# A change to a kernel

A Trainium2 kernel in Tile. Each change is traced through the code before it is run; then its result is given, and at the end why.

## The inputs

From the reference program:

~~~python
D_MODEL = 1024
BATCH = 1
SEQ = 256
DEPTH = 2
RNN_WIDTH = 1024
RNN_BLOCKS = 16
RNN_CONV = 4
LRU_C = 8.0
NSA_HEADS = 16
NSA_KV_HEADS = 4
HEAD_DIM = 64
GQA_REP = NSA_HEADS // NSA_KV_HEADS
CMP_BLOCK = 32
CMP_STRIDE = 16
CMP_HIDDEN = 128
SLC_BLOCK = 64
SLC_TOPK = 4
WINDOW = 256
Q_CHUNK = 64
FORCE_BONUS = 1.0e4
ROPE_THETA = 500000.0
ROPE_DIM = HEAD_DIM // 4
SC_WIDTH = D_MODEL
SC_CONV = 3
D_FF = 2816
FFN_CONV = 3
EPS = 1e-6
NEG = -1e30
AB_SPLITS = (RNN_WIDTH, RNN_WIDTH, NSA_HEADS * HEAD_DIM) + (NSA_KV_HEADS * HEAD_DIM,) * 6 + (3 * NSA_HEADS,)
AB_IN = sum(AB_SPLITS)
AB_MIX = RNN_WIDTH + NSA_HEADS * HEAD_DIM
GRID_W = 64
CTX_LEN = 256
MIX_W = D_MODEL
POOL_W = MIX_W // 2
POOL_GROUPS = 4
POOL_WINDOWS = (2, 4, 8, 16)
POOL_GC = POOL_W // POOL_GROUPS
MLA_HEADS = 8
QK_NOPE = 64
QK_ROPE = 32
V_HEAD = 64
Q_LORA = D_MODEL // 4
KV_LORA = D_MODEL // 4
IN_W = POOL_W + Q_LORA + KV_LORA + QK_ROPE
ROPE_AXIS = QK_ROPE // 2
ROPE_BASE = 10000.0
Q_BLOCK = 128
def setup_inputs(seed=0):
    out = dict(first_inputs(seed))
    for name, value in second_inputs(seed + 1).items():
        if name != "x":
            out[name + "_2"] = value
    return out
def setup_inputs(seed=0):
    import zlib
    import numpy as np
    out = dict(_drawn_inputs(seed))
    spreads = {}
    factors = {'norm_ffn_post': 3.023,
     'lru_b_r': 8.0,
     'lru_b_i': 6.581,
     'cmp_pe_k': 8.0,
     'cmp_pe_v': 7.321,
     'sc_conv_b': 5.784,
     'ffn_conv_b': 3.211,
     'ctx_2': 8.0,
     'c_ctx_2': 8.0,
     'ada_b_2': 3.625,
     'pool_scale_2': 50.67,
     'q_norm_2': 8.0,
     'q_up_2': 8.0,
     'kv_norm_2': 8.0,
     'kv_up_2': 5.479,
     'hy_conv_b_2': 8.0,
     'hy_fb1_2': 6.082,
     'hy_fb2_2': 5.454,
     'hy_fb3_2': 3.773,
     'hy_freq_2': 8.0}
    for name, (base, spread) in spreads.items():
        noise = np.random.default_rng([zlib.crc32(name.encode()), seed]).standard_normal(out[name].shape)
        drawn = base * np.exp(spread * noise) if base else spread * noise
        out[name] = __import__('jax').numpy.asarray(drawn.astype(out[name].dtype))
    for name, factor in factors.items():
        out[name] = (out[name] * factor).astype(out[name].dtype)
    return out
~~~

## The kernel

This version passes the check below. Parts that the changes do not touch are left out, as marked.

~~~python
import math
from contextlib import ExitStack, contextmanager, nullcontext
import numpy as np
import concourse.bass as bass
import concourse.bacc as bacc
import concourse.tile as tile
from concourse import mybir
from concourse.bass_utils import run_bass_kernel_spmd
F32 = mybir.dt.float32
F32R = mybir.dt.float32r
BF16 = mybir.dt.bfloat16
I32 = mybir.dt.int32
# ... lines 13 to 16 left out
T = 256
D = 1024
# ... lines 19 to 22 left out
TAIL = 4
# ... lines 24 to 29 stand in the diff
SPIN = {}
WIDE = {'mla': 1}
WSPLIT = {'ab': 2, 'ffn0': 2, 'sc': 2, 'mla': 1, 'ffn2': 2}
PIN = ()
EPIN = (mybir.EngineType.Activation, )
FFB = [(512 * i, 512) for i in range(5)] + [(2560, 256)]
NEG = -1.0e30
def shape_constants():
# ... lines 38 to 40 left out
    inv = (500000.0 ** (-np.arange(8) / 8.0)).astype(f)
# ... lines 42 to 59 left out
    inv = (10000.0 ** (-np.arange(0, 16, 2) / 16.0)).astype(f)
# ... lines 61 to 68 left out
    k["k_mc"], k["k_ms"], k["k_mrot"] = c.astype(f), s.astype(f), rot.astype(f)
    band = np.zeros((4, T, T))
    for g, win in enumerate((2, 4, 8, 16)):
        for q in range(T):
            lo, hi = max(q - win // 2, 0), min(q + win // 2, T)
# ... lines 74 to 90 stand in the diff
    ba = (bands * wa).astype(f).astype(np.float64)
    k["k_z"] = np.ascontiguousarray(np.concatenate([tt, np.cos(ba), -np.sin(ba)], axis=-1).astype(f).T)
    deltas = np.abs(np.linspace(math.log(1e-2) / 1.5, math.log(1e-2) / 0.3, D, dtype=f))
    dec = np.exp((-tt * deltas[None, :]).astype(f).astype(np.float64))
    r = np.zeros((128, 128 + 128 + 64 + 8))
# ... lines 96 to 109 left out
class Unit:
    def __init__(self, src, shape, pieces=(), run=None, weight=1, also=None, fine=False):
        self.src = src if isinstance(src, list) else [(slice(0, 128), src)]
        self.shape, self.pieces, self.run, self.weight, self.also, self.fine = shape, pieces, run, weight, also, fine
        self.v = self.home = None
class Kern:
    def __init__(self, ctx, tc, a):
        self.ctx, self.tc, self.nc, self.a = ctx, tc, tc.nc, a
# ... lines 118 to 124 left out
        self.ring = P("ring", 1)
        self.free = [(self.ring, f"u{i}") for i in range(RING)]
        self.more, self.upto, self.out = [], 0, []
        self.spl = P("spl", 1)
# ... lines 129 to 132 left out
        self.rows = D_("rows", 4)
        self.accp = D_("accp", 2)
        self.t8 = D_("t8", 1)
        self.sm = D_("sm", 2)
        self.vecs = D_("vecs", 4)
# ... lines 138 to 143 stand in the diff
        self.eps6 = self.const.tile([128, 1], F32, name="eps6")
# ... lines 145 to 147 left out
    def nm(self, s):
        self.n += 1
        return f"{s}{self.n}"
    def dma(self, out, src, eng=None):
# ... lines 152 to 155 left out
    def cload(self, name, shape, src=None, pool=None, eng=0):
        t = (pool or self.const).tile(shape, F32, name=self.nm(name))
        self.dma(t, self.a[name] if src is None else src, self.nc.scalar if eng == 0 else eng)
        return t
    def ps(self):
        return self.psp.tile([128, 512], F32, tag="ps", name=self.nm("ps"))
# ... lines 162 to 177 left out
    def in_order(self, *engines, behind=True):
        bb = self.nc.cur_bb.bb.instructions
        n = len(bb)
        yield
        bb, E = self.nc.cur_bb.bb.instructions, mybir.EngineType
        for e in engines or (E.PE, E.Activation, E.DVE):
            prev = next((i for i in reversed(bb[:n]) if i.engine == e), None) if behind else None
            for i in bb[n:]:
                if i.engine == e:
                    if prev is not None:
                        self.tc.add_manual_dep(i, prev.name, mybir.DependencyInfo(mybir.DependencyClass.NoSync, mybir.DependencyReason.DATA), reason="order")
                    prev = i
    def pinned(self, what):
        return self.in_order(mybir.EngineType.Activation, mybir.EngineType.DVE) if what in PIN else nullcontext()
    def add(self, units, mods=(), lo=0.08, hi=0.85):
        mods, at = list(mods), 0.0
# ... lines 194 to 200 left out
    def start(self):
        for i, u in enumerate(self.stream):
            u.at = i
            if u.run is not None or not u.pieces:
                self.order.append((u, None, True))
# ... lines 206 to 214 stand in the diff
            slots = self.more if self.more and self.nl < self.upto else self.free
# ... lines 216 to 236 left out
    def freed(self, u=None):
        slots, slot = (u or self.out.pop(0)).home
        slots.append(slot)
        self.load()
    def widen_split(self, stack, n, upto):
        pool = stack.enter_context(self.tc.tile_pool(name=self.nm("wides"), bufs=1, reuse_waits="tile"))
        self.smore, self.supto = [(pool, f"x{i}") for i in range(n)], upto
        self.ahead()
    def widen_tail(self):
        n, upto = self.tail
        if n:
            self.widen_split(self.stage, n, upto)
    def ahead(self, split=True, most=10 ** 6):
        while self.ns < len(self.order) and most and self.ns != self.limit:
            u, p, last = self.order[self.ns]
            if u.v is None:
                return
            if u.run is not None:
                self.mods(1)
                continue
            elif p is not None:
                slots = self.smore if self.smore and u.at < self.supto else self.sfree
                if not split or not slots:
                    return
                view, shape = p
                slot = slots.pop(0)
                with self.pinned("split"):
                    op = self.split(view(u.v), shape, *slot)
                op.home = slots, slot
                most -= 1
                self.order[self.ns] = (u, op, last)
                if last:
                    self.freed(u)
            self.ns += 1
# ... lines 271 to 276 left out
    def mods(self, n):
        while n and self.ns < len(self.order) and self.order[self.ns][0].run is not None and self.order[self.ns][0].v is not None:
            u = self.order[self.ns][0]
            with self.pinned("mods"):
                u.run(u.v)
# ... lines 282 to 287 stand in the diff
            self.nt += 1
        assert self.nt < self.ns
        op = self.order[self.nt][1]
        self.order[self.nt] = None
# ... lines 292 to 295 left out
        for _ in range(n):
# ... lines 297 to 301 left out
        for _ in range(n):
# ... lines 303 to 305 left out
    def raw(self):
# ... lines 307 to 314 left out
    def blk(self, w, c0, n, how="T"):
# ... lines 316 to 318 left out
        view = {"T": lambda v: v.rearrange("p j (q c) -> p j q c", c=128),
                "N": lambda v: v}[how]
        shape = [jp, n] if how == "N" else [jp, q, 128]
        return [Unit(wv[:, j:j + jn, c0:c0 + n], [jn, n], [(lambda v, b=b: view(v[:, b:b + jp, :]), shape) for b in (0, jp)])
                for j in range(0, 8, jn)]
    def rowu(self, w):
        pc = [(lambda v, i=i: v[:, i, :], [D]) for i in range(2)]
        return [Unit(w[:, i:i + 2, :], [2, D], pc) for i in range(0, w.shape[1], 2)]
    def chunk(self, w, c, vecs, fin, bias=None, mul=None, pool=None, fast=False):
# ... lines 328 to 338 stand in the diff
                            nc.vector.tensor_scalar(acc, v[:, j, :], sc, None, op0=ALU.mult)
                        elif fast and j0 + j == 7:
                            for sl in (slice(0, 512), slice(512, 1024)):
# ... lines 342 to 348 stand in the diff
                    self.fin.append((len(vecs), lambda: fin(*st.pop("acc"), *([st["g"]] if bias is not None else []))))
            return go
        def also():
            st["b"] = self.vecs.tile([128, D], F32, tag="brow", name=self.nm("b"), bufs=1)[0:1]
# ... lines 353 to 357 left out
    def flush(self, keep=0):
        while sum(n for n, _ in self.fin) > keep:
            self.fin.pop(0)[1]()
    def acc_cols(self, acc, bias, name, fast=False, then=lambda t, sl: None):
# ... lines 362 to 374 left out
        for h, ps in enumerate(self.transposed(acc)):
# ... lines 376 to 389 left out
        return bass.AP(tensor=src1d.tensor, offset=src1d.offset, ap=[[0, 128], [1, D]])
    def rowb(self, src1d, pool=None, tag="row", **kw):
        t = (pool or self.rows).tile([128, D], F32, tag=tag, name=self.nm("row"), **kw)
        self.nc.scalar.dma_start(t, self.bcast(src1d))
        return t
    def params(self, *items, func=None, eng=None):
        n = sum(s.shape[0] for it in items for s in it[1:])
        rows = self.vecs.tile([128, 128], F32, tag="prow", name=self.nm("prow"))[:n]
        group, r = {"rows": rows, "n": n, "func": func}, 0
        for name, *srcs in items:
            r0 = r
            for src in srcs:
                self.dma(rows[r:r + src.shape[0], :], src, eng)
                r += src.shape[0]
            self.par[name] = (group, r0, r - r0)
    def col(self, name):
        group, r, n = self.par[name]
        if "cols" not in group:
            ps = self.ps()
            self.nc.tensor.matmul(ps[:, :group["n"]], group["rows"], self.ident[:group["n"], :group["n"]], start=True, stop=True)
            group["cols"] = t = self.const.tile([128, group["n"]], F32, name=self.nm("pcol"))
            if group["func"] is None:
                self.nc.vector.tensor_copy(t, ps[:, :group["n"]])
            else:
                self.nc.scalar.activation(t, ps[:, :group["n"]], group["func"])
        return group["cols"][:, r:r + n]
    def preload(self, func):
        t = self.tn(1)
        self.tc.keep_in_program_order(self.nc.scalar.activation(t, self.eps6, func))
# ... lines 419 to 424 left out
        acc = self.tn(1)
# ... lines 426 to 443 left out
        fs = [self.sm.tile([128, 4, 128], F32, tag="pn", name=self.nm("hf")) for _ in range(2)]
# ... lines 445 to 468 left out
        o = self.sm.tile([128, D], F32, tag="xn", name=self.nm("xn"))
# ... lines 470 to 475 left out
    def defer(self, *steps):
        self.later.append(list(steps))
# ... lines 478 to 486 left out
    def drain(self):
        while self.later:
            self.step()
    def halves(self, ops, n, hT, pss):
        jp = 8 // len(ops)
        def go(m, ks):
            for k in ks:
                for j in range(jp):
                    jj = k * jp + j
                    self.mm(pss[m][:, :n], hT.v(lambda t: t[:, jj, m * 128:(m + 1) * 128]), ops[k].v(lambda t: t[:, j]), jj == 0, jj == 7)
# ... lines 497 to 511 left out
        rows = []
        for m, _ in enumerate(self.halves(ops, n, hT, pss)):
            r = self.sm.tile([128, 512], F32, tag="pn", name=self.nm("r"))[:, :n]
# ... lines 515 to 538 left out
        for i, ps in enumerate(pss):
# ... lines 540 to 553 left out
    def out_rows(self, acts, pss, first, last, tail=0):
        def go(i, m, act, w, hs=(0, 1)):
            for h in hs:
                self.mm(pss[m][h], act.v(lambda t: t[:, m * 128:(m + 1) * 128]), w.v(lambda t: t[:, h * 512:(h + 1) * 512]),
                        first and i == 0, last and i == len(acts) - 1)
        n = len(acts) - tail
        for i, w in enumerate(self.pieces(n)):
            act = acts[i]()
            for m in range(2):
                go(i, m, act, w)
        if tail:
            ws = [self.take() for _ in range(tail)]
            ops = [acts[n + i]() for i in range(tail)]
            with self.in_order(mybir.EngineType.PE):
                for m in range(2):
                    for h in range(2):
                        for i in range(tail):
                            go(n + i, m, ops[i], ws[i], (h,))
# ... lines 572 to 576 left out
                    t = self.sm.tile([128, 2, 2, T], F32R, tag="xn", name=self.nm("act"))
# ... lines 578 to 584 left out
    def post_rms(self, xs, pss, G, norm=True):
        nc = self.nc
        hs = [slice(0, 512), slice(512, 1024)]
# ... lines 588 to 603 left out
                o = self.sm.tile([128, D], F32, tag="xn", name=self.nm("xn"))
# ... lines 605 to 662 left out
    def ffn(self, hT, sp, conv, early=None):
        nc = self.nc
        acc = None
        nb = len(FFB)
        S = [{} for _ in FFB]
# ... lines 668 to 679 left out
                y = self.sm.tile([128, 2, T], F32, tag="pn", name=self.nm("cv"))
# ... lines 681 to 735 left out
        cw, cb = self.col("sc_conv_w").rearrange("p (k q) -> p k q", k=3), self.col("sc_conv_b")
# ... lines 737 to 756 left out
        for k, ev in enumerate((ev_cg, ev_v, ev_bg)):
# ... lines 758 to 761 left out
        acc = self.acc4()
        self.widen_tail()
        self.out_rows([lambda q=q: Op(h=yh[:, q, :], l=yl[:, q, :]) for q in range(8)], acc, True, True, TAIL)
        return acc
    def rope_T(self, out, raw, rot, C, S, n, w, b0=0):
        nc = self.nc
        ps = self.ps()
# ... lines 769 to 771 left out
        pv = ps[pr, :n * w].rearrange("p (n t) -> p n t", n=n)
        cb = C[:, None, :].to_broadcast([p, n, w])
        sb = S[:, None, :].to_broadcast([p, n, w])
        t = self.sm.tile([128, 512], F32, tag="pn", name=self.nm("rp"))
        tv = t[pr, :n * w].rearrange("p (n t) -> p n t", n=n)
        nc.vector.tensor_tensor(tv, pv, sb, op=ALU.mult)
        nc.vector.tensor_tensor(out, raw, cb, op=ALU.mult)
# ... lines 779 to 797 left out
        def first():
            self.params(("lru", *lru))
# ... lines 800 to 832 left out
        self.half = sp.tile([128, 16], F32, name="lhalf")
        nc.vector.tensor_scalar(self.half, pc[:, 40:56], 0.5, None, op0=ALU.mult)
        return pc, r, bd
    def mixer_ab(self, hT, sp, lru_stack, lp):
# ... lines 837 to 842 left out
        gates = sp.tile([128, 2, 48], F32, name="gates")
# ... lines 844 to 891 left out
        cp = cst.enter_context(tc.tile_pool(name=self.nm("cmp"), bufs=1))
        perow, w2 = self.cmpc
        C, S, rot = self.abc
        def compress(which, ps):
            kc2 = cp.tile([128, 5, 128], F32, tag="kc2", name=self.nm("kc2"), bufs=2)
            hid = cp.tile([128, 121], F32, tag="hid", name=self.nm("hid"))
# ... lines 898 to 945 left out
        def kpair(br):
            def ev(q0, n, ps):
                raw = self.sm.tile([128, 2, T], F32, tag="xn", name=self.nm("kraw"))
# ... lines 949 to 967 left out
        nc.vector.tensor_scalar(gates, gates, 0.5, 0.5, op0=ALU.mult, op1=ALU.add)
# ... lines 969 to 971 left out
            g = self.sm.tile([128, 512], F32, tag="pn", name=self.nm("g"))
# ... lines 973 to 978 left out
        self.drain()
        cst.close()
# ... lines 981 to 992 stand in the diff
        cm = sp.tile([128, 2, 15], F32, name="cm")
# ... lines 994 to 996 left out
        mkf = self.sm.tile([128, 128], F32, tag="diag", name="mkf", bufs=1)
# ... lines 998 to 1003 left out
    def compressed(self, m, p, qT, kcmp, gates):
        nc = self.nc
        cm, co, _, _ = self.masks
        mx, sm = self.tn(16), self.tn(16)
        bc = lambda t: t[:, :, None].to_broadcast([128, 16, 15])
        ps = self.ps()
# ... lines 1010 to 1015 left out
        nc.vector.tensor_reduce(sm, p, axis=AX.X, op=ALU.add)
# ... lines 1017 to 1019 left out
        nc.vector.tensor_tensor(p, p, bc(sm), op=ALU.mult)
    def nsa(self, qr, kk, vv, pc, vcmp, gates):
        nc, a = self.nc, self.a
        _, _, mk, idb = self.masks
        with self.tc.tile_pool(name=self.nm("nsa"), bufs=1) as ap:
# ... lines 1025 to 1027 left out
            def where(h):
                i, s, g = h // 2, h % 2, h // 4
                return i, s, g, kk[(g + s) % 2][s * 64:s * 64 + 64, g // 2]
# ... lines 1031 to 1050 left out
            def transposes(n):
                i, s, g, _ = where(n)
# ... lines 1053 to 1061 left out
                t = self.sm.tile([128, 2, 384], F32, tag="xn", name=self.nm("pT"))
# ... lines 1063 to 1069 left out
            def values(n):
                i, s, g, _ = where(n)
# ... lines 1072 to 1079 left out
                    nc.tensor.matmul(o[:, 128:256], v[:, 1, :], t[:, b, 256:384], start=False, stop=b == 1)
# ... lines 1081 to 1089 stand in the diff
                    transposes(n - 1)
# ... lines 1091 to 1158 left out
        x = self.sm.tile([128, 2, 256], F32, tag="pn", name=self.nm("lat"))
# ... lines 1160 to 1201 left out
        def first():
            self.flush()
            self.ctxT = self.to_hT(cx, md["A_c"], md["B_c"])
# ... lines 1205 to 1208 left out
    def pool_mla(self, hT, sp):
        nc, a = self.nc, self.a
        kT, kvT, ku = self.kT, self.kvT, self.ku
        C, S, rot = self.mc
        yT = sp.tile([128, 8, T], F32, name="yT")
        qlT = self.sm.tile([128, 2, T], F32, tag="xn", name="qlT")
        pn = self.sm.tile([128, 2, 512], F32, tag="xn", name="pn")
# ... lines 1216 to 1241 left out
            d = self.sm.tile([128, 512], F32, tag="pn", name=self.nm("d"))
# ... lines 1243 to 1273 left out
            t = self.sm.tile([128, 4, T], F32, tag="xn", name=self.nm("pT"))
# ... lines 1275 to 1299 left out
        for _ in range(4):
# ... lines 1301 to 1305 left out
        acc = self.acc4()
        self.out_rows(self.pair_ops(yT, 8), acc, True, True, TAIL)
        return acc
    def hy_units(self):
# ... lines 1310 to 1316 stand in the diff
            rows += self.rowu(wo[q0 * 128:(q0 + 4) * 128, :].rearrange("(q p) n -> p q n", p=128))
        return x1 + v + raw + x0 + rows
# ... lines 1319 to 1341 stand in the diff
            y = self.sm.tile([128, 512], F32, tag="pn", name=self.nm("hc"))
            for e in range(n):
                p, o = ps[:, e * T:(e + 1) * T], y[:, e * T:(e + 1) * T]
                q = 8 * sec + q0 + e
                nc.scalar.activation(o, p, AF.Identity, bias=cb[:, q:q + 1], scale=cw[:, 1, q:q + 1])
# ... lines 1347 to 1351 left out
        def ev_x1(q0, n, ps):
            nc.scalar.copy(vx[:, q0:q0 + n, :], pairs(conv(1, q0, n, ps), n))
        def ev_v(q0, n, ps):
            v = vx[:, q0:q0 + n, :]
            nc.vector.tensor_tensor(v, v, pairs(conv(2, q0, n, ps), n), op=ALU.mult)
        def ev_x0(q0, n, ps):
# ... lines 1358 to 1381 stand in the diff
            hs[h] = [self.sm.tile([128, 2, 512], F32, tag="xn", name=self.nm("hs")) for _ in range(2)]
            for m in range(2):
                s, d = hs[h][0][:, m, :], hs[h][1][:, m, :]
# ... lines 1385 to 1392 stand in the diff
                nc.vector.tensor_tensor(t, pss[1], dec[:, m, cs], op=ALU.mult)
                if m == 0:
                    nc.vector.memset(t[0:1, :], 0.0)
                nc.vector.tensor_tensor(d, s, t, op=ALU.subtract)
                nc.vector.tensor_tensor(s, s, t, op=ALU.add)
        def spectrum_k(h):
            K[h] = k = sp.tile([128, 5, 512], F32, tag="K", name=self.nm("K"))
# ... lines 1400 to 1430 stand in the diff
                nc.vector.tensor_tensor(y[:, f, :], pr, kr, op=ALU.mult)
                nc.vector.tensor_tensor(y[:, f, :], y[:, f, :], t, op=ALU.subtract)
                t = self.sm.tile([128, 512], F32, tag="pn", name=self.nm("pn"))
                nc.vector.tensor_tensor(t, pr, ki, op=ALU.mult)
# ... lines 1435 to 1458 stand in the diff
        spectrum_k(0)
        product(0)
        taps(1)
        block(ev_x0, 1)
        inverse(0)
        v_rows(1)
        spectrum_k(1)
        product(1)
        acc = self.acc4()
        acts = self.pair_ops(vx, 8)
        self.out_rows(acts[:4], acc, True, False)
        inverse(1)
        for _ in range(3):
            self.freed()
# ... lines 1473 to 1490 left out
    def moe(self, xs, md, gb, post):
# ... lines 1492 to 1494 left out
        one = self.ctx.enter_context(tc.tile_pool(name="mone", bufs=1, side="right", reuse_waits="tile"))
        kc = self.cload("k_moe", [128, 328], pool=one)
        slots, eids = kc[:, 0:128], kc[:, 320:328]
# ... lines 1498 to 1506 left out
        ps = self.ps()
# ... lines 1508 to 1516 left out
            t = self.sm.tile([128, 8, 128], F32, tag="xn", name=self.nm("zT"))
# ... lines 1518 to 1524 left out
        def route(m, pl):
# ... lines 1526 to 1542 left out
            def gates():
# ... lines 1544 to 1553 left out
        with self.in_order():
# ... lines 1555 to 1563 left out
            gates = [route(0, l0)]
            l1 = logits(1, b1)
            self.preload(AF.Exp)
            if post:
                self.done(TAIL, False)
            self.ahead(most=3)
            gates.append(route(1, l1))
# ... lines 1571 to 1592 stand in the diff
            nc.vector.tensor_scalar(over, ps[:, 0:8], 128.5, None, op0=ALU.is_gt)
            gt = f32(one, [8, 8], "gt")
            nc.vector.tensor_tensor(gt, over[:, None, :].to_broadcast([128, 8, 8]), below, op=ALU.mult)
            nc.vector.tensor_reduce(ork, gt, axis=AX.X, op=ALU.add)
# ... lines 1597 to 1603 stand in the diff
                    for m in range(2):
                        nc.vector.tensor_tensor(tmp, src[:, m, :], oh, op=ALU.mult)
# ... lines 1606 to 1615 stand in the diff
                S = got["S"] = f32(wk, [2, 128], "S", bufs=1)
                for m in range(2):
                    nc.vector.tensor_scalar(S[:, m, :], slots, pcol(m), None, op0=ALU.is_equal)
                got["x"] = x = f32(wk, [8, 128], "raw", bufs=1)
                got["st"] = wk.tile([128, 2, 128], F32R, tag="ST", name=self.nm("ST"))
                pss = [self.ps(), self.ps()]
                for m in range(2):
                    for j in range(8):
                        i = j % 4
                        nc.tensor.matmul(pss[j // 4][:, i * 128:(i + 1) * 128], xs[m][:, j * 128:(j + 1) * 128], S[:, m, :], start=m == 0 and i == 0, stop=m == 1 and i == 3)
                for f in meanwhile:
                    f()
                for j in range(8):
                    p = pss[j // 4][:, j % 4 * 128:j % 4 * 128 + 128]
                    if both and j > 3:
                        nc.vector.tensor_scalar(x[:, j, :], p, A[:, j:j + 1], B[:, j:j + 1], op0=ALU.mult, op1=ALU.add)
                    else:
                        nc.scalar.activation(x[:, j, :], p, AF.Identity, scale=A[:, j:j + 1], bias=B[:, j:j + 1])
                if not both:
                    slots_T()
# ... lines 1636 to 1697 left out
        def experts(pcols, gcols, meanwhile=(), then=()):
# ... lines 1699 to 1733 left out
                f()
# ... lines 1735 to 1741 stand in the diff
            dyn = lambda w: [w[bass.ds(ev, 1), :, :].rearrange("o k n -> (o k) n")]
            self.stream = self.moe_units(dyn(wg), dyn(wu), dyn(wd), [0])
            self.order, self.nl, self.ns, self.nt, self.upto = [], 0, 0, 0, len(self.stream)
# ... lines 1745 to 1769 left out
def body(ctx, tc, a, stages):
    K = Kern(ctx, tc, a)
# ... lines 1772 to 1774 left out
    rows = lambda v: v.rearrange({1: "(r p) -> r p", 2: "k (r p) -> (k r) p", 3: "l k (r p) -> (l k r) p"}[len(v.shape)], p=128)
# ... lines 1776 to 1779 left out
    def params(n):
        names = set(K.par)
        if n == 0:
            if has("mla", "ffn2", "hy", "moe"):
                K.params(("c_2", rows(a["c_2"])), ("c_ctx", rows(a["c_ctx_2"])), func=AF.Silu)
            if has("ffn0"):
                K.params(("conv0", rows(a["ffn_conv_w"][0]), rows(a["ffn_conv_b"][0])))
            if has("sc"):
                K.params(*[(n, rows(a[n][0])) for n in ("sc_conv_w", "sc_conv_b")])
        else:
            if has("ffn1"):
                K.params(("conv1", rows(a["ffn_conv_w"][1]), rows(a["ffn_conv_b"][1])))
            if has("mla", "ffn2", "hy", "moe"):
# ... lines 1793 to 1799 stand in the diff
        K.params(("c", rows(a["c"])), func=AF.Silu)
    place = PLACE or {"ab0": [(0, 0), (0, 1)], "ab": [(0, 2), (0, 3), (0, 4)], "ffn0": [(0, 5), (1, 0), (1, 1), (1, 2), (1, 3)],
             "sc": [(1, 4)], "ffn1": [(2, 0), (2, 1), (1, 5), (2, 2)],
             "mla": [(2, 3), (2, 4)], "ffn2": [(2, 5), (3, 0), (3, 1), (3, 2), (3, 3)], "hy": [(3, 4), (3, 5)], "moe": []}
# ... lines 1804 to 1806 left out
    first = next(s for s in STAGES if s in stages)
# ... lines 1808 to 1820 left out
    for s in STAGES:
        if s not in stages:
            continue
        more = []
        if s == "ab":
            u, more = K.ab_units()
# ... lines 1827 to 1849 left out
    ident = K.cload("k_ident", [128, 130])
    K.ident, K.two = ident[:, :128], ident[:30, 128:130]
    K.preload(AF.Silu)
    xs = []
# ... lines 1854 to 1866 left out
    if "ab" not in stages:
        K.drain()
    stack = lambda: ExitStack()
# ... lines 1870 to 1872 left out
        K.stage, K.tail = ExitStack(), (WSPLIT.get(s, 0), ends[s])
# ... lines 1874 to 1908 left out
        K.rest = lambda: K.affine_hT(hT, 1, K.transposed(x1), A, B)
# ... lines 1910 to 1913 left out
        rows = K.ln_rows(l, k)
# ... lines 1915 to 1917 left out
        sp = open_stage("ab")
# ... lines 1919 to 1929 left out
        sp = open_stage("ffn0")
# ... lines 1931 to 1936 left out
        sp = open_stage("sc")
# ... lines 1938 to 1946 left out
            t = K.sm.tile([128, D], F32, tag="xn", name=K.nm("ctx"))
# ... lines 1948 to 1952 left out
        sp = open_stage("ffn1")
# ... lines 1954 to 1966 left out
    if "mla" in stages:
        K.drain()
        sp = open_stage("mla")
# ... lines 1970 to 1972 left out
            acc = K.pool_mla(hT, sp)
# ... lines 1974 to 1996 stand in the diff
        K.flush()
        K.drain()
        K.moe(xs, md[3], gb, post)
# ... lines 2000 to 2017 left out
STAGES = ("ab", "ffn0", "sc", "ffn1", "mla", "ffn2", "hy", "moe")
# ... lines 2019 to 2028 left out
~~~

## The check

Each version is built for the chip and then run in the instruction-level simulator with its race detector on. The run must end, and the outputs must be finite and agree with the reference within bounds. A version can fail by a data race, a semaphore race, a deadlock, NaN or inf, wrong values, a read of memory that it has not written, or a refusal by the build. The simulator fills memory that was never written with NaN and refuses most reads of bytes that still belong to an earlier tile. Tile gives a tile its slot at its first write; tiles of one tag take their slots in the order in which the code first writes them, while other ready work may be reordered; a deadlock over slots is found when the kernel is built.

## Change 1, to the kernel above

~~~diff
--- before.py
+++ after.py
@@ -24,6 +24,8 @@
 MRING = 7
 MSPLIT = 0
 STEP2 = 1
+HS = 2
+LATE = 1
 ABK = 16
 PLACE = None
 BEHIND = 0
@@ -74,17 +76,19 @@
             band[g, lo:hi, q] = 1.0 / (hi - lo)
             band[g, q, q] -= 1.0
     k["k_band"] = band.astype(f)
-    fr = np.arange(T)
-    ph = 2 * np.pi * ((t[:, None] * fr[None, :]) % 512) / 512
+    fr = np.concatenate([np.arange(0, T, 2), np.arange(1, T, 2)])
+    w = 2 * np.pi / 512
+    ph = w * (t[:, None] * fr[None, :] % 512)
     alt = np.where(t % 2 == 0, 1.0, -1.0)
-    C, S0 = np.cos(ph), -np.sin(ph)
-    S0[:, 0] = 0.0
-    S1 = S0.copy(); S1[:, 0] = alt
     k["k_alt"] = alt.reshape(T, 1).astype(f)
-    Gr = np.cos(ph.T) * np.where(fr == 0, 1.0, 2.0)[:, None] / 512
-    Gi = -np.sin(ph.T) * 2.0 / 512
-    Gi[0] = alt / 512
-    k["k_four"] = np.concatenate([C, S1, Gr, Gi]).astype(f)
+    half = w * ((2 * t[:128, None] + 1) * fr[None, :] % 1024) / 2
+    fwd = np.stack([np.cos(half), -np.sin(half)])
+    inv = np.where(fr == 0, 1.0, 2.0)[None, :, None] / 512 * fwd.transpose(0, 2, 1)
+    fwd[1, :, 0] = alt[:128]
+    inv[1, 0] = alt[:128] / 512
+    fwd = fwd.reshape(2, 128, 2, 128).transpose(2, 1, 0, 3).reshape(256, 256)
+    inv = inv.reshape(2, 2, 128, 128)
+    k["k_four"] = np.concatenate([np.cos(ph), -np.sin(ph), fwd, np.concatenate([inv[0, 0], inv[1, 1]], 1), np.concatenate([inv[0, 1], inv[1, 0]], 1)]).astype(f)
     tt = np.linspace(0.0, 1.0, T, dtype=f)[:, None]
     wa = (f(2.0 * math.pi / T) * t.astype(f))[:, None]
     bands = np.linspace(1e-4, 15, 16, dtype=f)[None, :]
@@ -138,6 +142,7 @@
         self.n = 0
         self.stream, self.order, self.fin, self.later, self.par = [], [], [], [], {}
         self.at, self.rest, self.between, self.limit, self.loading = {}, None, None, None, True
+        self.odd = 0
         self.nl = self.ns = self.nt = 0
         self.onesb = self.const.tile([128, 128], F32, name="onesb")
         nc.gpsimd.memset(self.onesb, 1.0)
@@ -206,9 +211,9 @@
             else:
                 self.order += [(u, p, k == len(u.pieces) - 1) for k, p in enumerate(u.pieces)]
         self.load()
-    def widen(self, stack, n, upto):
-        pool = stack.enter_context(self.tc.tile_pool(name=self.nm("wide"), bufs=1, reuse_waits="tile"))
-        self.more, self.upto = [(pool, f"v{i}") for i in range(n)], upto
+    def widen(self, stack, n, upto, late=0):
+        pools = [stack.enter_context(self.tc.tile_pool(name=self.nm("wide"), bufs=1, reuse_waits="tile")) for _ in range(n)]
+        self.more, self.upto = [(p, "v") for p in pools[late:] + pools[:late]], upto
         self.load()
     def load(self):
         while self.loading and self.nl < len(self.stream):
@@ -282,6 +287,16 @@
             self.freed(u)
             self.ns += 1
             n -= 1
+    def half_mod(self):
+        if self.ns < len(self.order):
+            u = self.order[self.ns][0]
+            if u.run is not None and u.v is not None:
+                with self.in_order(mybir.EngineType.DVE):
+                    u.run(u.v, (self.odd,))
+                if self.odd:
+                    self.freed(u)
+                    self.ns += 1
+                self.odd = 1 - self.odd
     def take(self):
         self.ahead()
         while self.order[self.nt][0].run is not None:
@@ -328,11 +343,11 @@
         nc, wv = self.nc, w.rearrange("(j p) n -> p j n", p=128)
         st = {}
         def run(j0):
-            def go(v):
-                if j0 == 0:
+            def go(v, js=(0, 1)):
+                if j0 == 0 and 0 in js:
                     self.flush(keep=2 - len(vecs))
                     st["acc"] = [self.accp.tile([128, D], F32, tag="acc", name=self.nm("acc")) for _ in vecs]
-                for j in range(2):
+                for j in js:
                     for s, acc in zip(vecs, st["acc"]):
                         sc = self.col(s)[:, j0 + j:j0 + j + 1]
                         if j0 + j == 0:
@@ -342,7 +357,7 @@
                                 self.last = nc.vector.scalar_tensor_tensor(acc[:, sl], v[:, j, sl], sc, acc[:, sl], op0=ALU.mult, op1=ALU.add)
                         else:
                             self.last = nc.vector.scalar_tensor_tensor(acc, v[:, j, :], sc, acc, op0=ALU.mult, op1=ALU.add)
-                if j0 == 6:
+                if j0 == 6 and 1 in js:
                     if bias is not None:
                         acc = st["acc"][0]
                         nc.gpsimd.tensor_tensor(acc[0:1, :], acc[0:1, :], st["b"], op=ALU.add)
@@ -981,12 +996,15 @@
         oT = self.nsa(qr, kk, vv, pc, vcmp, gates)
         lru_stack.close()
         self.limit = None
-        self.flush()
+        if self.odd:
+            self.half_mod()
         self.preload(AF.Sqrt)
         self.widen_tail()
         acc = self.acc4()
         acts = self.pair_ops(hsc, 8) + self.pair_ops(oT, 8)
-        self.out_rows(acts, acc, True, True, TAIL)
+        self.out_rows(acts[:8], acc, True, False)
+        self.flush()
+        self.out_rows(acts[8:], acc, False, True, TAIL)
         return acc
     def nsa_masks(self, sp):
         nc, a = self.nc, self.a
@@ -1081,9 +1099,7 @@
                 if s == 1:
                     nc.vector.tensor_copy(oT[:, i, :], po.pop(i)[:, 0:T])
             for n in range(18):
-                if n % 2:
-                    with self.in_order(mybir.EngineType.DVE):
-                        self.mods(1)
+                self.half_mod()
                 if n < 16:
                     scores(n)
                 if 1 <= n < 17:
@@ -1310,7 +1326,9 @@
         a = self.a
         w, wo = a["hy_in_w_2"][0], a["hy_out_w_2"][0]
         x0, x1, v = (self.blk(w, c, 512) + self.blk(w, c + 512, 512) for c in (0, 1024, 2048))
-        raw = [Unit([(slice(0, 64), a["hy_fout_2"][0])], [2048]), Unit(a["k_dec"].rearrange("(m p) c -> p m c", p=128), [2, 1024]),
+        skip = a["hy_skip_2"][0]
+        skip = bass.AP(tensor=skip.tensor, offset=skip.offset, ap=[[D, 1], [0, 2], [1, D]])
+        raw = [Unit([(slice(0, 64), a["hy_fout_2"][0].rearrange("k (s n) -> k s n", s=2)), (slice(64, 65), skip)], [2, 1024]), Unit(a["k_dec"].rearrange("(m p) c -> p m c", p=128), [2, 1024]),
                Unit(a["k_four"].rearrange("(g p) n -> p g n", p=128), [8, 256])]
         rows = []
         for q0 in (0, 4):
@@ -1319,23 +1337,48 @@
     def hy_setup(self, sp):
         nc, a = self.nc, self.a
         w1 = sp.tile([64, 3, 64], F32, name="fw")
-        nc.scalar.dma_start(w1[:33, 0, :], a["hy_fw1_2"][0])
-        nc.scalar.dma_start(w1[:, 1, :], a["hy_fw2_2"][0])
-        nc.scalar.dma_start(w1[:, 2, :], a["hy_fw3_2"][0])
         fb = sp.tile([64, 4], F32, name="fb")
-        for i, n in enumerate(("hy_fb1_2", "hy_fb2_2", "hy_fb3_2", "hy_freq_2")):
-            nc.scalar.dma_start(fb[:, i:i + 1], a[n][0].rearrange("(p o) -> p o", o=1))
-        for i in range(3):
-            nc.vector.tensor_tensor(fb[:, i:i + 1], fb[:, i:i + 1], fb[:, 3:4], op=ALU.mult)
-        z = self.cload("k_z", [33, T], pool=sp)
-        w = self.col("hy")
-        cw, cb, sk = w[:, 0:72].rearrange("p (k q) -> p k q", k=3), w[:, 72:96], w[:, 96:104]
         alt = sp.tile([128, 2, 1], F32, name="alt")
-        nc.scalar.dma_start(alt, a["k_alt"].rearrange("(m p) o -> p m o", p=128))
-        self.hy = w1, fb, z, cw, cb, sk, alt
+        z = sp.tile([33, T], F32, name="z")
+        last = sp.tile([65, T], F32, name="fl")
+        c1 = 6.28125
+        c2 = float((np.float32(2 * math.pi - c1).view(np.uint32) & np.uint32(0xFFFFF000)).view(np.float32))
+        c3 = 2 * math.pi - c1 - c2
+        hid = [z]
+        def load():
+            eng = nc.scalar
+            eng.dma_start(w1[:33, 0, :], a["hy_fw1_2"][0])
+            eng.dma_start(w1[:, 1, :], a["hy_fw2_2"][0])
+            eng.dma_start(w1[:, 2, :], a["hy_fw3_2"][0])
+            for i, n in enumerate(("hy_fb1_2", "hy_fb2_2", "hy_fb3_2", "hy_freq_2")):
+                eng.dma_start(fb[:, i:i + 1], a[n][0].rearrange("(p o) -> p o", o=1))
+            eng.dma_start(z, a["k_z"])
+            eng.dma_start(alt, a["k_alt"].rearrange("(m p) o -> p m o", p=128))
+        def first():
+            for i in range(3):
+                nc.vector.tensor_tensor(fb[:, i:i + 1], fb[:, i:i + 1], fb[:, 3:4], op=ALU.mult)
+            nc.vector.memset(last[64:65, :], 0.0)
+            nc.vector.memset(last[64:65, 0:1], 1.0)
+            w = self.col("hy")
+            self.hy = hid, w[:, 0:72].rearrange("p (k q) -> p k q", k=3), w[:, 72:96], alt
+        def layer(i):
+            x = hid[-1]
+            ps = self.ps()
+            nc.tensor.matmul(ps[:64, :T], w1[:x.shape[0], i, :], x, start=True, stop=True)
+            y = last[0:64] if i == 2 else sp.tile([64, T], F32, tag="fy", name=self.nm("fy"), bufs=2)
+            k = sp.tile([64, T], F32, tag="fk", name=self.nm("fk"))
+            nc.vector.tensor_scalar(y, ps[:64, :T], fb[:, 3:4], fb[:, i:i + 1], op0=ALU.mult, op1=ALU.add)
+            nc.vector.tensor_scalar(k, y, 1.0 / (2 * math.pi), 12582912.0, op0=ALU.mult, op1=ALU.add)
+            nc.vector.tensor_scalar(k, k, 12582912.0, None, op0=ALU.subtract)
+            for c in (c1, c2, c3):
+                nc.vector.scalar_tensor_tensor(y, k, -c, y, op0=ALU.mult, op1=ALU.add)
+            nc.vector.tensor_scalar(y, y, 3.1415925, -3.1415925, op0=ALU.min, op1=ALU.max)
+            nc.scalar.activation(y, y, AF.Sin)
+            hid.append(last if i == 2 else y)
+        return load, first, lambda: layer(0), lambda: layer(1), lambda: layer(2)
     def hyena(self, hT, sp):
         nc, a = self.nc, self.a
-        w1, fb, z, cw, cb, sk, alt = self.hy
+        hid, cw, cb, alt = self.hy
         vx = sp.tile([128, 8, T], F32, name="vx")
         x0 = sp.tile([128, 8, T], F32, name="x0")
         def conv(sec, q0, n, ps):
@@ -1358,24 +1401,6 @@
             nc.scalar.copy(x0[:, q0:q0 + n, :], pairs(conv(0, q0, n, ps), n))
         def block(ev, h, **kw):
             self.proj_T(4, hT, lambda q0, n, ps: ev(4 * h + q0, n, ps), **kw)
-        c1 = 6.28125
-        c2 = float((np.float32(2 * math.pi - c1).view(np.uint32) & np.uint32(0xFFFFF000)).view(np.float32))
-        c3 = 2 * math.pi - c1 - c2
-        hid = [z]
-        def layer(i):
-            x = hid[-1]
-            ps = self.ps()
-            nc.tensor.matmul(ps[:64, :T], w1[:x.shape[0], i, :], x, start=True, stop=True)
-            y = sp.tile([64, T], F32, tag="fy", name=self.nm("fy"), bufs=2)
-            k = sp.tile([64, T], F32, tag="fk", name=self.nm("fk"))
-            nc.vector.tensor_scalar(y, ps[:64, :T], fb[:, 3:4], fb[:, i:i + 1], op0=ALU.mult, op1=ALU.add)
-            nc.vector.tensor_scalar(k, y, 1.0 / (2 * math.pi), 12582912.0, op0=ALU.mult, op1=ALU.add)
-            nc.vector.tensor_scalar(k, k, 12582912.0, None, op0=ALU.subtract)
-            for c in (c1, c2, c3):
-                nc.vector.scalar_tensor_tensor(y, k, -c, y, op0=ALU.mult, op1=ALU.add)
-            nc.vector.tensor_scalar(y, y, 3.1415925, -3.1415925, op0=ALU.min, op1=ALU.max)
-            nc.scalar.activation(y, y, AF.Sin)
-            hid.append(y)
         hs, K, Y, vn = {}, {}, {}, {}
         def taps(h):
             cs = slice(h * 512, h * 512 + 512)
@@ -1385,8 +1410,8 @@
                 pss = []
                 for k in range(2):
                     ps = self.ps()
-                    fv = fo[:64, k * D + h * 512:k * D + h * 512 + 512]
-                    nc.tensor.matmul(ps, hid[-1][:, m * 128:(m + 1) * 128], fv, start=True, stop=True)
+                    n = 65 - k
+                    nc.tensor.matmul(ps, hid[-1][:n, m * 128:(m + 1) * 128], fo[:n, k, cs], start=True, stop=True)
                     pss.append(ps)
                 t = self.sm.tile([128, 512], F32, tag="pn", name=self.nm("pn"))
                 nc.vector.tensor_tensor(s, pss[0], dec[:, m, cs], op=ALU.mult)
@@ -1400,31 +1425,32 @@
             for i in range(4):
                 ps = self.ps()
                 for m in range(2):
-                    nc.tensor.matmul(ps, dft[:, i // 2, m, (i % 2) * 128:(i % 2) * 128 + 128], hs[h][i // 2][:, m, :], start=m == 0, stop=m == 1)
+                    nc.tensor.matmul(ps, four[:, 2 * (i // 2) + m, (i % 2) * 128:(i % 2) * 128 + 128], hs[h][i // 2][:, m, :], start=m == 0, stop=m == 1)
                 nc.scalar.copy(k[:, i, :], ps)
                 if i == 0:
                     nc.scalar.copy(k[:, 4, :], ps)
-                if i == 2:
-                    nc.vector.memset(k[0:1, 2, :], 0.0)
             ps = self.ps()
             for m in range(2):
                 nc.tensor.matmul(ps[0:1, :], alt[:, m, :], hs[h][0][:, m, :], start=m == 0, stop=m == 1)
             nc.scalar.copy(k[0:1, 4, :], ps[0:1, :])
         def v_rows(h):
+            e = self.sm.tile([128, 2, 4, 128], F32, tag="xn", name=self.nm("fold"))
+            v = vx[:, 4 * h:4 * h + 4, :]
+            for i, op in enumerate((ALU.add, ALU.subtract)):
+                nc.vector.tensor_tensor(e[:, i], v[:, :, 0:128], v[:, :, 255:127:-1], op=op)
             vn[h] = t = sp.tile([128, 2, 512], F32, tag="vn", name=self.nm("vn"))
-            for m in range(2):
+            for i in range(2):
                 ps = self.ps()
                 for q in range(4):
-                    nc.tensor.transpose(ps[:, q * 128:(q + 1) * 128], vx[:, 4 * h + q, m * 128:(m + 1) * 128], self.ident)
-                nc.scalar.copy(t[:, m, :], ps)
+                    nc.tensor.transpose(ps[:, q * 128:(q + 1) * 128], e[:, i, q, :], self.ident)
+                nc.scalar.copy(t[:, i, :], ps)
         def product(h):
             k = K[h]
             Y[h] = y = sp.tile([128, 4, 512], F32, tag="Y", name=self.nm("Y"))
             for f in range(2):
                 pr, pi = self.ps(), self.ps()
                 for p, i in ((pr, 0), (pi, 1)):
-                    for m in range(2):
-                        nc.tensor.matmul(p, dft[:, i, m, f * 128:(f + 1) * 128], vn[h][:, m, :], start=m == 0, stop=m == 1)
+                    nc.tensor.matmul(p, four[:, 4 + f, i * 128:(i + 1) * 128], vn[h][:, (f + i) % 2, :], start=True, stop=True)
                 kr, ki, kb = k[:, f, :], k[:, 2 + f, :], k[:, 4 if f == 0 else 1, :]
                 t = self.sm.tile([128, 512], F32, tag="pn", name=self.nm("pn"))
                 nc.vector.tensor_tensor(t, pi, ki, op=ALU.mult)
@@ -1435,24 +1461,23 @@
                 nc.vector.tensor_tensor(y[:, 2 + f, :], pi, kb, op=ALU.mult)
                 nc.vector.tensor_tensor(y[:, 2 + f, :], y[:, 2 + f, :], t, op=ALU.add)
         def inverse(h):
-            for q in range(4):
+            for q in (0, 2):
                 ps = self.ps()
-                for i in range(4):
-                    nc.tensor.matmul(ps[:, :T], Y[h][:, i, q * 128:(q + 1) * 128], idf[:, i // 2, i % 2, :], start=i == 0, stop=i == 3)
-                v = vx[:, 4 * h + q, :]
-                nc.vector.scalar_tensor_tensor(v, v, sk[:, 4 * h + q:4 * h + q + 1], ps[:, :T], op0=ALU.mult, op1=ALU.add)
-                nc.vector.tensor_tensor(v, v, x0[:, 4 * h + q, :], op=ALU.mult)
-        block(ev_x1, 0)
-        layer(0)
-        block(ev_x1, 1)
-        layer(1)
-        block(ev_v, 0)
-        layer(2)
-        block(ev_v, 1)
+                pv = ps.rearrange("p (q e t) -> p q e t", q=2, e=2)
+                for e in range(2):
+                    for o in range(2):
+                        for n, (i, w) in enumerate((((0, 0), (3, 1)), ((1, 0), (2, 1)))[o]):
+                            nc.tensor.matmul(pv[:, e, o, :], Y[h][:, i, (q + e) * 128:(q + e + 1) * 128], four[:, 6 + o, w * 128:(w + 1) * 128], start=n == 0, stop=n == 1)
+                odd = self.sm.tile([128, 2, 128], F32, tag="pn", name=self.nm("odd"))
+                nc.scalar.copy(odd, pv[:, :, 1, :])
+                v = vx[:, 4 * h + q:4 * h + q + 2, :]
+                nc.vector.tensor_tensor(v[:, :, 0:128], pv[:, :, 0, :], odd, op=ALU.add)
+                nc.vector.tensor_tensor(v[:, :, 255:127:-1], pv[:, :, 0, :], odd, op=ALU.subtract)
+                nc.vector.tensor_tensor(v, v, x0[:, 4 * h + q:4 * h + q + 2, :], op=ALU.mult)
+        for ev in (ev_x1, ev_v):
+            for h in range(2):
+                block(ev, h)
         fo, dec, four = (self.raw() for _ in range(3))
-        dec = dec
-        four = four.rearrange("p (i k m) n -> p i k m n", i=2, k=2)
-        dft, idf = four[:, 0], four[:, 1]
         taps(0)
         v_rows(0)
         block(ev_x0, 0)
@@ -1571,22 +1596,24 @@
         self.dense.close()
         self.loading = True
         wk = self.ctx.enter_context(tc.tile_pool(name="mwk", bufs=2, reuse_waits="tile"))
-        self.widen(self.ctx, MRING, len(self.stream))
+        self.widen(self.ctx, MRING, len(self.stream), LATE)
         self.smore = []
         if MSPLIT:
             self.widen_split(self.ctx, MSPLIT, len(self.stream))
         acc = one.tile([128, 2, D], F32, name="acc")
         row = [self.rowb(a[n][1, 0], wk, t, bufs=1) for n, t in (("ln_g_2", "yh"), ("ln_b_2", "yl"))]
-        def start(m):
+        def start(m, k):
             with self.in_order(mybir.EngineType.DVE):
-                nc.vector.scalar_tensor_tensor(acc[:, m], xs[m], math.sqrt(2.0), row[0], op0=ALU.mult, op1=ALU.mult)
-                nc.vector.scalar_tensor_tensor(acc[:, m], row[1], math.sqrt(2.0), acc[:, m], op0=ALU.mult, op1=ALU.add)
+                if k == 0:
+                    nc.vector.scalar_tensor_tensor(acc[:, m], xs[m], math.sqrt(2.0), row[0], op0=ALU.mult, op1=ALU.mult)
+                else:
+                    nc.vector.scalar_tensor_tensor(acc[:, m], row[1], math.sqrt(2.0), acc[:, m], op0=ALU.mult, op1=ALU.add)
         posk = one.tile([128, 4, 2, 1], F32, name="posk")
         gatek = one.tile([128, 4, 2, 1], F32, name="gatek")
         ek = one.tile([128, 4], F32, name="ek")
         eki = one.tile([128, 5], I32, name="eki")
         over, ork, tmp = (one.tile([128, 8], F32, name=n) for n in ("over", "ork", "otmp"))
-        def overfull():
+        def count():
             ps = self.ps()
             for m in range(2):
                 nc.tensor.matmul(ps[:, 0:8], oneb, selb[:, m, :], start=m == 0, stop=m == 1)
@@ -1597,7 +1624,8 @@
             nc.vector.memset(posk, 0.0)
             nc.vector.memset(gatek, 0.0)
             nc.vector.memset(ek, 0.0)
-            for k in range(3):
+        def full(k):
+            with self.in_order(mybir.EngineType.DVE):
                 oh = self.tn(8)
                 nc.vector.scalar_tensor_tensor(oh, ork, float(k), over, op0=ALU.is_equal, op1=ALU.mult)
                 for src, dst in ((pos, posk), (gate, gatek)):
@@ -1606,10 +1634,12 @@
                         nc.vector.tensor_reduce(dst[:, k, m, :], tmp, axis=AX.X, op=ALU.add)
                 nc.vector.tensor_tensor(tmp, eids, oh, op=ALU.mult)
                 nc.vector.tensor_reduce(ek[:, k:k + 1], tmp, axis=AX.X, op=ALU.add)
+        def full_end():
             nc.vector.tensor_scalar(posk, posk, -128.0, None, op0=ALU.add)
             nc.vector.tensor_reduce(tmp[:, 0:1], over, axis=AX.X, op=ALU.add)
             nc.vector.tensor_copy(eki[:, 0:4], ek)
             nc.vector.tensor_copy(eki[:, 4:5], tmp[:, 0:1])
+        overfull = [count, *[lambda k=k: full(k) for k in range(3)], full_end]
         def gather(pcol, both=False, meanwhile=()):
             got = {}
             def first():
@@ -1735,7 +1765,7 @@
             self.drain()
         wg, wu, wd = a["moe_gate_2"][0], a["moe_up_2"][0], a["moe_down_2"][0]
         experts([lambda m, e=e: pos[:, m, e:e + 1] for e in range(8)], [lambda m, e=e: gate[:, m, e:e + 1] for e in range(8)],
-                [*gates, lambda: self.preload(AF.Silu), lambda: self.ahead(most=2)], [self.ahead, lambda: self.defer(lambda: start(0), lambda: start(1), overfull)])
+                [*gates, lambda: self.preload(AF.Silu), lambda: self.ahead(most=2)], [self.ahead, lambda: self.defer(*[lambda: None] * 9, *[lambda m=m, k=k: start(m, k) for m in range(2) for k in range(2)], *[lambda: None] * 20, *overfull)])
         n_over = nc.values_load(eki[0:1, 4:5], min_val=0, max_val=3)
         with tc.For_i(0, n_over, 1):
             ev = nc.values_load(eki[0:1, 0:1], engines=(mybir.EngineType.SP,), min_val=0, max_val=7)
@@ -1793,7 +1823,7 @@
                 K.params(("ada_b", rows(a["ada_b_2"])), ("ln_g", rows(a["ln_g_2"])))
                 K.params(("ln_b", rows(a["ln_b_2"])), *[(n, rows(a[n + "_2"][0])) for n in ("q_norm", "kv_norm", "pool_scale") if has("mla")])
             if has("hy"):
-                K.params(("hy", *[rows(a[n][0]) for n in ("hy_conv_w_2", "hy_conv_b_2", "hy_skip_2")]))
+                K.params(("hy", *[rows(a[n][0]) for n in ("hy_conv_w_2", "hy_conv_b_2")]))
         names = [n for n in K.par if n not in names]
         K.defer(*[lambda: None] * 3, lambda: [K.col(n) for n in names])
     if md[0]:
@@ -1974,23 +2004,31 @@
         post = K.post_ln(xs, acc, md[2]["G_1"])
         K.stage.close()
     mst.close()
+    if "hy" in stages:
+        hst = stack()
+        net = K.hy_setup(pool(hst, "net"))
     if "ffn2" in stages:
         sp = open_stage("ffn2")
         hT = enter(md[2], "A_2", "B_2", K.ln_cols(0, 0))
         affine(0, 0)
+        if "hy" in stages:
+            K.defer(net[0], *[lambda: None] * HS, *net[1:])
         with spin("ffn2"):
             acc = K.ffn(hT, sp, None)
         post = K.post_ln(xs, acc, md[2]["G_2"])
         K.stage.close()
     if "hy" in stages:
+        if "ffn2" not in stages:
+            K.defer(*net)
+        K.drain()
         sp = open_stage("hy")
         hT = enter(md[3], "A_1", "B_1", K.ln_cols(0, 1))
-        K.hy_setup(sp)
         affine(0, 1)
         with spin("hy"):
             acc = K.hyena(hT, sp)
         post = K.post_ln(xs, acc, md[3]["G_1"])
         K.stage.close()
+        hst.close()
     if "moe" in stages:
         gb = K.ln_cols(1, 0)
         K.ahead(False)
~~~

### Trace

1. The diff, hunk by hunk.
 - Constants HS and LATE are added.
 - `k_four` is rebuilt with even-then-odd frequencies and half-sample folded matrices.
 - `self.odd` is added. `widen` makes one pool per slot, tag "v".
 - `half_mod` runs half of a mod unit. `chunk`'s `go` takes `js`.
 - In `mixer_ab`, `flush` moves between two `out_rows` calls. The `nsa` loop calls `half_mod` 18 times.
 - `hy_units` loads `fo` as [2, 1024] with a skip row on partition 64.
 - `hy_setup` becomes five deferred steps in pool "net". The layers leave `hyena`.
 - `taps` uses 65 or 64 rows. `spectrum_k` reads `four` and drops a memset.
 - `v_rows` folds into a new tile of tag "xn" in `sm`. `product` and `inverse` are rewritten, with a new "pn" tile `odd`.
 - MoE `start` and `overfull` are cut into steps behind empty steps. The `hy` params lose skip, and the stages open and close `hst`.

2. Does the new `k_four` still have 1024 rows? cos and -sin give 256 each, `fwd` 256, and the two `inv` concatenations 128 each, so 1024 x 256 and 8 groups. Groups 0-1 are cos, 2-3 sin, 4-5 forward by frequency half, 6-7 inverse. `four[:, 2 * (i // 2) + m, ...]`, `four[:, 4 + f, ...]` and `four[:, 6 + o, ...]` index these correctly.

3. Is the fold right? With x = t + 0.5, replacing t by 255 - t gives cos a factor (-1)^f and sin a factor -(-1)^f. Even f therefore pairs cos with the sum and sin with the difference, and odd f the reverse. `vn[h][:, (f + i) % 2, :]` chooses 0, 1, 1, 0, as needed. The Nyquist column `fwd[1, :, 0] = alt[:128]` uses the difference, and alt[255-t] = -alt[t], so it sums over all 256. `inv` is a fresh array made before that assignment, and its row `inv[1, 0]` lies in the odd part (Y index 2, group 7, w = 1). Row 0 of k[2] is -sin(0) = 0, which is why the memset may go.

4. Skip: `last[64, 0]` is 1 and the rest of that row 0, so k = 0 adds skip at t = 0, where the printed `dec` expression gives exp(0) = 1. k = 1 uses 64 rows. Both `s + t` and `s - t` keep skip because `t[0:1]` is cleared. The writers of rows 0-63 (layer 2) and row 64 (`first`) precede the read. Whether left-out lines change `dec` before it is stored is not printed.

5. PSUM in `inverse`: four groups share one bank, each finishing its two matmuls before the next starts. The Trainium skill's PSUM page says `first_mm` clears bits and not data, so a finished group keeps its values. The two DVE ops take one PSUM input each, with `odd` in SBUF. This closes.

6. `half_mod`: at n = 0 it runs js (0,), at n = 1 (1,), then frees and advances. 18 calls do at most nine units, as nine odd n did before. Could `ahead` run a whole unit while `odd` is 1? After `nsa`, `if self.odd: self.half_mod()` precedes `widen_tail`, which is the printed call to `ahead`. The moved `flush` takes PSUM beside `acc4`, whose count is left out.

7. `hst` opens before stage ffn2 and closes after stage hy, which nests. `K.drain()` leaves no deferred step, so `first` has run before `hyena` unpacks `self.hy`. Pool "net" is about 6 KiB more in ffn2. The total cannot be formed.

8. Now the tag "xn". `self.sm = D_("sm", 2)`: is 2 the number of slots? `accp` is built the same way, and `flush(keep=2 - len(vecs))` agrees with two acc slots there. None of the "xn" calls in `taps` and `v_rows` passes its own `bufs`. So the tag has two slots.

9. Trace of `hyena` from `taps(0)`. `hs[h] = [self.sm.tile([128, 2, 512], F32, tag="xn", ...) for _ in range(2)]` makes two tiles, and both s and d are written for m = 0 and 1. Both slots are now held. Their last readers are the matmuls of `spectrum_k(0)`, `hs[h][i // 2][:, m, :]`, and the alt matmul on `hs[h][0]`.

10. The next call is `v_rows(0)`, before `spectrum_k(0)`. It makes `e = self.sm.tile([128, 2, 4, 128], F32, tag="xn", ...)`, a third live "xn" tile. Its first write, the ALU.add fold on VectorE, needs a slot of hs[0], and that comes only after `spectrum_k(0)` has read it. In the old text `v_rows` transposed `vx` directly and took no "xn" slot, so this holding is new.

11. Can `spectrum_k(0)` be moved ahead, since it does not read `e`? Its matmuls write `self.ps()` tiles of tag "ps". The transposes of `v_rows(0)` also write "ps" tiles, `nc.tensor.transpose(ps[...], e[:, i, q, :], self.ident)`, and these come earlier in the code. Tiles of one tag are first written in code order. So `spectrum_k`'s first PSUM write waits on the `v_rows` transposes, the transposes wait on `e`, `e` waits for a slot of hs[0], and hs[0] waits on `spectrum_k`. The cycle is closed with no timing in it.

12. Could a slot open otherwise? hs[0][1] is read for i = 2 and 3, also in `spectrum_k(0)`, and hs[0][0] for i = 0 and 1. Neither is freed early. Older "xn" tiles only occupy the slots before hs. The second half repeats the pattern: `taps(1)`, `inverse(0)`, `v_rows(1)`, `spectrum_k(1)`.

13. MoE: `start` now sits behind nine empty steps, and its rows hold tags "yh" and "yl" of `wk`. Whether the first expert reuses those tags before then is in left-out lines, so this stays open. `overfull` is followed by `drain` before `eki` is loaded.

14. Weighing: the algebra, the skip row and the half units hold, while the ffn2 space and the MoE delays stay undecided. The fold tile asks a two-slot tag for a third live tile, and the PSUM order stops its release. That is certain on every schedule and would be found as the kernel is built. The forecast is a deadlock over slots. The remaining doubt is that the definition of `D_` is left out.

Verdict before the run: it deadlocks (chance of passing: 12 in 100).

### Result

The version deadlocked.

~~~text
DeadlockException: Deadlock detected!
Tile h1934_12070 (needed by I-12072, InstTensorCopy from kernel.py::179) is waiting for a slot of tag 'w3h' of pool 'spl' (bufs=1); all of that tag's slots are held by h1901_11847.
Tile u1936_12074 (needed by I-12075, InstDMACopy from kernel.py::158) is waiting for a slot of tag 'u3' of pool 'ring' (bufs=1); all of that tag's slots are held by u1910_11902.
Tile fold1928_12028 (needed by I-12029, InstTensorTensor from kernel.py::1440) is waiting for a slot of tag 'xn' of pool 'sm' (bufs=2); all of that tag's slots are held by hs1920_12007, hs1921_12008.
If the tiles on a line above must be live at the same time, raise bufs= for their tag or give some of them another tag.
  line 2063, in kernel: with tile.TileContext(nc) as tc, ExitStack() as ctx:
~~~

## Trying a fix

Steps 9 to 11 found this. `fold1928_12028` is the tile `e`, and `hs1920_12007` and `hs1921_12008` hold both 'xn' slots of 'sm' until `spectrum_k(0)`. The waits on 'w3h' and 'u3' are likely knock-on. One repair is fold storage outside 'xn': one half at a time fits 'pn'.

~~~diff
--- before.py
+++ after.py
@@ -1435,13 +1435,12 @@
             nc.scalar.copy(k[0:1, 4, :], ps[0:1, :])
         def v_rows(h):
-            e = self.sm.tile([128, 2, 4, 128], F32, tag="xn", name=self.nm("fold"))
             v = vx[:, 4 * h:4 * h + 4, :]
+            vn[h] = t = sp.tile([128, 2, 512], F32, tag="vn", name=self.nm("vn"))
             for i, op in enumerate((ALU.add, ALU.subtract)):
-                nc.vector.tensor_tensor(e[:, i], v[:, :, 0:128], v[:, :, 255:127:-1], op=op)
-            vn[h] = t = sp.tile([128, 2, 512], F32, tag="vn", name=self.nm("vn"))
-            for i in range(2):
+                e = self.sm.tile([128, 4, 128], F32, tag="pn", name=self.nm("fold"))
+                nc.vector.tensor_tensor(e, v[:, :, 0:128], v[:, :, 255:127:-1], op=op)
                 ps = self.ps()
                 for q in range(4):
-                    nc.tensor.transpose(ps[:, q * 128:(q + 1) * 128], e[:, i, q, :], self.ident)
+                    nc.tensor.transpose(ps[:, q * 128:(q + 1) * 128], e[:, q, :], self.ident)
                 nc.scalar.copy(t[:, i, :], ps)
         def product(h):
~~~

Each fold half is 512 floats per partition, the size 'pn' already serves, so no space is added. Its earlier 'pn' tenants are read without waiting on the `spectrum_k` call that follows, and the four transposes release it. Both calls of `v_rows` then run while two hs tiles stay live, with values unchanged. The risk left is a fault the deadlock hid, in the new inverse, the delayed MoE steps or left-out lines. Chance of passing: 77 in 100.

The patched version passed the check.

The run confirms that the patched version builds and passes; it was not run on a chip. The patch cures the fault for the check and keeps the order of `hyena` and the whole fold. It gives up only the one "xn" tile that held both fold halves: each half now takes a "pn" slot of its own, from the slots that `taps` and `conv` also use. That the 'w3h' and 'u3' waits were knock-on stays a guess over left-out lines, which the pass fits.

## Why change 1 failed

Tiles of one tag are first written in code order, the stated Tile rule. It fixes the order of the "ps" tiles, so `spectrum_k(0)` could not run ahead and release hs. The order `taps(0)`, `v_rows(0)` also stood in the passing kernel, where `v_rows` transposed `vx` directly and took no "xn" tile.

On a chip. The build stops while the instructions are being ordered, so no program exists and nothing reaches a chip.

The trace in hindsight. Steps 8 to 12 decided it, and steps 8 to 11 hold. Step 8 inferred the slot count from `D_("sm", 2)` without the definition of `D_`; the message confirms it. Steps 6, 7 and 13 left the PSUM count, the space and the reuse of "yh" and "yl" open on left-out lines. The patched version changes none of those places, so the check accepts them there. Step 12's repeat in the second half was never reached by the failing build; the patch in `v_rows` covers both calls.

To carry over. When a change adds a scratch tile to a shared tag, count the tiles of that tag still unread at that point, and check whether their last readers can run first given the code order in which the tiles of each tag they write, here the PSUM tiles, are first written.
